# A change to a kernel

A Trainium2 kernel in raw Bass. Each change is traced through the code before it is run; then its result is given, and at the end why.

## The inputs

From the reference program:

~~~python
D_MODEL = 1024
BATCH = 1
SEQ = 256
DEPTH = 1
CHUNK = 64
Q_BLOCK = 128
EPS = 1e-6
FOX_HEADS = 8
FOX_HEAD_DIM = 64
FOX_WIDTH = FOX_HEADS * FOX_HEAD_DIM
GDN_HEADS = 4
GDN_HEAD_DIM = 128
GDN_WIDTH = GDN_HEADS * GDN_HEAD_DIM
CONV_WIDTH = 4
MIX_WIDTH = FOX_WIDTH + GDN_WIDTH
IN_SPLITS = (FOX_WIDTH, FOX_WIDTH, FOX_WIDTH, FOX_HEADS,
             GDN_WIDTH, GDN_WIDTH, GDN_WIDTH,
             GDN_HEADS, GDN_HEADS, GDN_WIDTH)
IN_WIDTH = 3 * FOX_WIDTH + FOX_HEADS + 4 * GDN_WIDTH + 2 * GDN_HEADS
MEM_LEN = 256
XA_HEADS = 4
XA_HEAD_DIM = D_MODEL // XA_HEADS
N_EXPERTS = 32
TOP_K = 4
D_EXPERT = D_MODEL
SWIGLU_LIMIT = 7.0
SWIGLU_ALPHA = 1.702
kernel_name = "hybrid_fox_gdn_xattn_moe_block"
_drawn_inputs = setup_inputs
def setup_inputs(seed: int = 0) -> dict:
    key = jax.random.key(seed)
    ks = jax.random.split(key, 32)
    L, D, F, E = DEPTH, D_MODEL, D_EXPERT, N_EXPERTS
    def nrm(k, shape, scale):
        return jax.random.normal(k, shape, jnp.float32) * scale
    def gain(k, shape):
        return 1.0 + 0.02 * jax.random.normal(k, shape, jnp.float32)
    dt = jnp.exp(jax.random.uniform(ks[9], (L, GDN_HEADS), jnp.float32, math.log(1e-3), math.log(1e-1)))
    return {
        "x": nrm(ks[0], (BATCH, SEQ, D), 1.0),
        "mem": nrm(ks[1], (BATCH, MEM_LEN, D), 1.0),
        "mix_norm": gain(ks[2], (L, D)),
        "w_in": nrm(ks[3], (L, D, IN_WIDTH), D ** -0.5),
        "b_forget": 3.0 + nrm(ks[4], (L, FOX_HEADS), 1.0),
        "fox_q_gain": gain(ks[5], (L, FOX_HEAD_DIM)),
        "fox_k_gain": gain(ks[6], (L, FOX_HEAD_DIM)),
        "fox_out_gain": gain(ks[7], (L, FOX_HEADS, FOX_HEAD_DIM)),
        "gdn_conv_w": nrm(ks[8], (L, 3 * GDN_WIDTH, CONV_WIDTH), CONV_WIDTH ** -0.5),
        "gdn_a_log": jnp.log(jax.random.uniform(ks[10], (L, GDN_HEADS), jnp.float32, 1.0, 16.0)),
        "gdn_dt_bias": dt + jnp.log(-jnp.expm1(-dt)),
        "gdn_out_gain": gain(ks[11], (L, GDN_HEAD_DIM)),
        "w_out": nrm(ks[12], (L, MIX_WIDTH, D), MIX_WIDTH ** -0.5),
        "xattn_norm": gain(ks[13], (L, D)),
        "mem_norm": gain(ks[14], (L, D)),
        "w_xq": nrm(ks[15], (L, D, D), D ** -0.5),
        "w_xkv": nrm(ks[16], (L, D, 2 * D), D ** -0.5),
        "xq_gain": gain(ks[17], (L, XA_HEAD_DIM)),
        "xk_gain": gain(ks[18], (L, XA_HEAD_DIM)),
        "w_xo": nrm(ks[19], (L, D, D), D ** -0.5),
        "moe_norm": gain(ks[20], (L, D)),
        "w_router": nrm(ks[21], (L, D, E), D ** -0.5),
        "b_router": nrm(ks[22], (L, E), 0.01),
        "w_gate_up": nrm(ks[23], (L, E, D, 2 * F), D ** -0.5),
        "b_gate_up": nrm(ks[24], (L, E, 2 * F), 0.01),
        "w_down": nrm(ks[25], (L, E, F, D), F ** -0.5),
        "b_down": nrm(ks[26], (L, E, D), 0.01),
    }
def setup_inputs(seed=0):
    import zlib
    import numpy as np
    out = dict(_drawn_inputs(seed))
    spreads = {}
    factors = {'gdn_out_gain': 2.936,
     'xattn_norm': 5.588,
     'mem_norm': 4.444,
     'xq_gain': 3.614,
     'xk_gain': 8.0,
     'b_gate_up': 42.085,
     'b_down': 48.46,
     'moe_norm': 5.89,
     'b_router': 8.0}
    for name, (base, spread) in spreads.items():
        noise = np.random.default_rng([zlib.crc32(name.encode()), seed]).standard_normal(out[name].shape)
        drawn = base * np.exp(spread * noise) if base else spread * noise
        out[name] = __import__('jax').numpy.asarray(drawn.astype(out[name].dtype))
    for name, factor in factors.items():
        out[name] = (out[name] * factor).astype(out[name].dtype)
    return out
~~~

## The kernel

This version passes the check below. Parts that the changes do not touch are left out, as marked.

~~~python
from contextlib import ExitStack
import concourse.bass as bass
from concourse import mybir
F32 = mybir.dt.float32
I32 = mybir.dt.int32
ALU = mybir.AluOpType
ACT = mybir.ActivationFunctionType
AX = mybir.AxisListType
P = 128
T = 256
TB = T // P
D = 1024
KD = D // P
EPS = 1e-6
FH, FD = 8, 64
GH, GD = 4, 128
CONV = 4
CHUNK = 64
XH, XD = 4, 256
NE, TOPK = 32, 4
# ... lines 21 to 30 left out
WIDE = 512
# ... lines 32 to 35 left out
PRE_FILLS = 17
JOB_FILLS = 12
def layer_kernel(nc, x, mem, mix_norm, w_in, b_forget, fox_q_gain, fox_k_gain, fox_out_gain,
# ... lines 39 to 42 left out
    with ctx:
        def sb(name, shape, dt=F32):
            return ctx.enter_context(nc.sbuf_tensor(name, shape, dt))
        def sem(name):
            return ctx.enter_context(nc.semaphore(name))
        ring = sb("ring", [P, OWN * SLOT])
        xs = sb("xs", [P, TB, D])
        hn = sb("hn", [P, TB, D])
        hT = sb("hT", [P, KD, T])
        mixT = sb("mixT", [P, KD, T])
        kvx = sb("kvx", [P, 4096])
        early = sb("early", [P, 4096])
        work = sb("work", [P, 7936])
        ident = sb("ident", [P, P])
        prefix = sb("prefix", [P, P])
        ones = sb("ones", [P, P])
        cprefix = sb("cprefix", [P, P])
        cones = sb("cones", [P, P])
# ... lines 61 to 66 left out
        fqk_gain = sb("fqk_gain", [P, 2])
        fout_gain = sb("fout_gain", [P, 4])
        gout_gain = sb("gout_gain", [P, 1])
        conv_w = sb("conv_w", [P, 12, CONV])
        gate_b = sb("gate_b", [P, 12])
        alog = sb("alog", [P, GH])
        brt = sb("brt", [P, NE])
        x_gain = sb("x_gain", [P, 2, 2])
        wsm = sb("wsm", [P, KD, 16])
        wr = sb("wr", [P, KD, NE])
        ss = sb("ss", [P, 8])
        rs = sb("rs", [P, 8])
# ... lines 79 to 90 left out
        frs = sb("frs", [P, TB, FH])
        grs = sb("grs", [P, TB, GH])
        xmx = sb("xmx", [P, XH, 2])
        xsum = sb("xsum", [P, XH, 2])
# ... lines 95 to 104 left out
        eps = sb("eps", [P, 1])
        flag = sb("flag", [P, 1], I32)
        ps = [ctx.enter_context(nc.psum_tensor(f"ps{i}", [P, WIDE], F32)) for i in range(8)]
        def cut(buf, base, *shape):
            n = 1
            for s in shape:
                n *= s
            v = buf[:, base:base + n]
            if len(shape) == 2:
                v = v.rearrange("p (a b) -> p a b", a=shape[0])
            if len(shape) == 3:
                v = v.rearrange("p (a b c) -> p a b c", a=shape[0], b=shape[1])
            return v
        kxT = cut(kvx, 0, KD, T)
        vx = cut(kvx, 2048, TB, D)
        mn = cut(early, 0, TB, D)
        mT = cut(early, 2048, KD, T)
        kbn = cut(early, 0, TB, GH, P)
        vb = cut(early, 1024, TB, GH, P)
        fqT = cut(work, 0, 4, T)
        fqz = mixT[:, :, :]
        fkT = cut(work, 1024, 4, T)
# ... lines 127 to 132 left out
        rn = cut(work, 7424, 2, T)
        G0 = PRE * SLOT
        raw = cut(ring, G0, 12, T + CONV - 1 + 1)
        cv = cut(ring, G0 + 3120, 12, T)
# ... lines 137 to 141 left out
        dec = cut(ring, G0 + 8240, TB, GH, P)
        AT = cut(ring, G0 + 9264, TB, GH, P)
        qkT = cut(ring, G0 + 10288, TB, GH, P)
        assert 11312 <= (OWN - PRE) * SLOT
        ATl = [cut(work, 0, TB, GH, P), cut(work, 1024, TB, GH, P)]
# ... lines 147 to 152 left out
        Sd = cut(ring, G0 + 512, GH, P)
# ... lines 154 to 161 stand in the diff
        uS = cut(work, 3072, 2, WIDE)
# ... lines 163 to 173 left out
        free = [sem(f"free{i}") for i in range(8)]
        s_mem, s_x = sem("mem_loaded"), [sem(f"x_loaded{tb}") for tb in range(TB)]
        s_par, s_par2 = sem("params_loaded"), sem("gate_weights_loaded")
        s_bgu = sem("expert_bias_loaded")
        s_const = sem("constants_built")
# ... lines 179 to 182 left out
        s_raw, s_sq, s_nrm = sem("projection_copied"), sem("squared"), sem("head_normed")
# ... lines 184 to 188 left out
        s_conv, s_silu = sem("conv_done"), sem("silu_done")
        s_garg, s_dec, s_kop, s_AT = (sem(n) for n in (
            "decay_argument", "decays_done", "gdn_operands", "gdn_matrices"))
# ... lines 192 to 194 left out
        s_xm, s_xe, s_xp, s_xpt, s_xo = (sem(n) for n in (
            "xattn_max", "xattn_exp", "xattn_probs", "xattn_probs_turned", "xattn_out"))
# ... lines 197 to 201 left out
        j_g, j_u, j_sg, j_a, j_T, j_aT = (sem(n) for n in (
            "job_gate", "job_up", "job_sigmoid", "job_act", "job_act_turn", "job_act_turned"))
        j_D, j_y, j_sc, j_add, j_ga, j_ct = (sem(n) for n in (
            "job_down", "job_rows_out", "job_scattered", "job_added", "job_gather", "job_weights_turn"))
        j_t = sem("job_product")
# ... lines 207 to 213 stand in the diff
        def plan(name, bank):
            turn[name] = (bank, uses[bank])
            uses[bank] += 1
        rot = [0]
        def plan_next(*names):
            for n in names:
                plan(n, rot[0] % 8)
                rot[0] += 1
        plan_next(*[f"xT{i}" for i in range(4)])
# ... lines 223 to 229 stand in the diff
                    plan(f"fcum{h // 2}", 6 + h // 2 % 2)
# ... lines 231 to 233 left out
        plan("fo0", 4)
# ... lines 235 to 248 stand in the diff
                        plan(f"Y{n}_{tb}", 2 + tb)
# ... lines 250 to 262 left out
        rot[0] = 0
# ... lines 264 to 278 stand in the diff
        plan_next("lg0", "lg1")
# ... lines 280 to 285 left out
        def into(pe, name):
            bank, before = turn[name]
            if before:
                pe.wait_ge(free[bank], before)
            return ps[bank]
        def filled(ins, name):
            ins.then_inc(full[turn[name][0]], 1)
        def bank_of(eng, name):
            bank, before = turn[name]
            eng.wait_ge(full[bank], before + 1)
            return ps[bank]
        def read(ins, name):
            ins.then_inc(free[turn[name][0]], 1)
# ... lines 299 to 319 left out
        def pre_w(pe, f):
            pe.wait_ge(landed[f % PRE], 16 * (f // PRE + 1))
            return slot(f % PRE).rearrange("p (k n) -> p k n", k=KD)
        def full_of(name):
            return full[turn[name][0]], turn[name][1] + 1
        def free_of(name):
            return free[turn[name][0]], turn[name][1] + 1
# ... lines 327 to 340 left out
        def _(sp):
            def pre_fill(f):
                if f >= PRE:
                    sp.wait_ge(*full_of(last_bank[f - PRE]))
                sp.dma_start(slot(f % PRE).rearrange("p (k n) -> p k n", k=KD), pre_fills[f]).then_inc(landed[f % PRE], 16)
# ... lines 346 to 363 left out
            def store(jobs):
                for n in range(2):
# ... lines 366 to 375 stand in the diff
                expert_fill(0, 0, m, 0, fresh=True)
            for f in range(PRE_FILLS - 3, PRE_FILLS):
                pre_fill(f)
            for m, name in ((6, "vx3"), (2, "qx3"), (7, f"xO{XH - 1}"), (0, "xo1"), (1, "xo3")):
                sp.wait_ge(*full_of(name))
# ... lines 381 to 403 left out
        def _(pool):
# ... lines 405 to 439 left out
            for n in range(len(LEVELS)):
                if n == 2:
                    pool.wait_ge(s_T0, 2)
                for tb in range(TB):
                    if n == 0:
                        pool.wait_ge(s_fo, TB)
                        pool.wait_ge(*free_of(f"kk{tb}"))
                        pool.wait_ge(*free_of(f"fT{tb}"))
                    if n >= 2:
                        pool.wait_ge(*full_of(f"X{n - 2}_{tb}"))
                    pool.tensor_tensor(ATl[n % 2][:, tb, :, :], AT[:, tb, :, :],
# ... lines 451 to 485 stand in the diff
                    for s, v in arrived[tb]:
                        act.wait_ge(s, v)
                    c = slice(cols + tb, cols + tb + 1)
# ... lines 489 to 506 stand in the diff
                        s, v = sq_read[i]
                        act.wait_ge(s, v)
                    act.wait_ge(s_raw, raws + i + 1)
                    ins = act.activation(sq[:, 2 * (i % 2):2 * (i % 2) + 2, :], b, ACT.Square)
                    read(ins, f"{name}{i}")
            act.wait_ge(s_gv, 2)
            act.wait_ge(*free_of("gate0"))
            act.wait_ge(*free_of("gate1"))
            link(act.activation(gabs[:, :, :], gv[:, :, 0:12], ACT.Abs))
            link(act.activation(gabs[:, :, :], gabs[:, :, :], ACT.Exp, scale=-1.0))
            act.activation(gln[:, :, :], gabs[:, :, :], ACT.Ln, bias=1.0).then_inc(s_gln, 1)
# ... lines 518 to 527 stand in the diff
                b = bank_of(act, f"fv{i}")
                read(act.activation(fv[:, i, :], b[:, :], ACT.Copy), f"fv{i}")
            for h in range(FH + 1):
                if h < FH:
# ... lines 532 to 534 left out
                    act.activation(fP[:, h % 2, 0:P], fS[:, h % 2, 0:P], ACT.Exp, bias=fmx[:, h, 0:1],
                                   accum_out=fsum[:, h, 0:1]).then_inc(s_fp, 1)
                    act.activation(fP[:, h % 2, P:3 * P], fS[:, h % 2, P:3 * P], ACT.Exp, bias=fmx[:, h, 1:2],
                                   accum_out=fsum[:, h, 1:2]).then_inc(s_fp, 1)
                if h >= 1:
# ... lines 540 to 542 left out
                    ins = act.activation(fPT[:, (h - 1) % 2, :], b[:, 0:3 * P], ACT.Copy)
# ... lines 544 to 550 stand in the diff
            for tb in range(TB):
                act.wait_ge(s_garg, 2 + tb)
# ... lines 553 to 581 stand in the diff
                    if n >= 2:
                        act.wait_ge(*full_of(f"YT{n - 1}_{tb}"))
# ... lines 584 to 592 left out
            for tb in range(TB):
# ... lines 594 to 627 stand in the diff
                act.activation(rt[:, tb, 3, :], lg[:, tb, :], ACT.Exp, bias=rcol[:, tb, 3:4]).then_inc(s_re, 1)
# ... lines 629 to 657 left out
        def _(dve):
            V = nc.vector
            steps = [0]
            def link(ins):
                steps[0] += 1
                ins.then_inc(s_dv, 1)
                dve.wait_ge(s_dv, steps[0])
            rooted = [0]
            def root_wait():
                rooted[0] += 1
                dve.wait_ge(s_root, rooted[0])
            def norm_rows(src, dst, cols, blocks=range(TB)):
# ... lines 670 to 676 stand in the diff
                    q, tb = i % 2, i // 2
# ... lines 678 to 685 left out
            dve.wait_ge(s_par, 16 * 14)
            for tb in range(TB):
                b = bank_of(dve, f"gate{tb}")
# ... lines 689 to 697 stand in the diff
                    ins = V.scalar_tensor_tensor(d, d, gain[c], r, ALU.mult, ALU.mult)
                    if c == tiles - 1:
                        ins.then_inc(s_nrm, 1)
                        dve.wait_ge(s_nrm, root)
# ... lines 702 to 711 left out
            V.reciprocal(beta[:, :, :], beta[:, :, :]).then_inc(s_nlf, 1)
# ... lines 713 to 720 stand in the diff
                    ins = V.scalar_tensor_tensor(d, fqT[r, 2 * i:2 * i + 2, :], fqk_gain[r, 0:1], rn[r, :, :],
                                                 ALU.mult, ALU.mult)
                    if half:
                        ins.then_inc(s_nrm, 1)
                        dve.wait_ge(s_nrm, i + 1)
# ... lines 726 to 757 left out
            for tb in range(TB):
# ... lines 759 to 761 left out
                dve.wait_ge(free[turn[f"fo{tb}"][0]], turn[f"fo{tb}"][1] + 1)
                if tb == 0:
                    dve.wait_ge(*full_of("fks1"))
# ... lines 765 to 771 stand in the diff
                read(V.tensor_copy(gcum[:, tb, :, :], b[:, 0:2 * GH].rearrange("p (a h) -> p a h", a=2)), f"GS{tb}")
                dve.wait_ge(free[turn[f"GS{tb}"][0]], turn[f"GS{tb}"][1] + 1)
            V.tensor_tensor(sc4[:, :, 2, :], gcum[:, :, 1, :], gcum[:, :, 0, :], ALU.subtract).then_inc(s_garg, 1)
            for tb in range(TB):
                b = bank_of(dve, f"GB{tb}")
                for h in range(GH):
                    ins = V.scalar_tensor_tensor(dec[:, tb, h, :], b[:, P * h:P * h + P], gcum[:, tb, 0, h:h + 1],
                                                 dmask[:, :], ALU.subtract, ALU.add)
                    if h < GH - 1:
                        link(ins)
                    else:
                        ins.then_inc(s_garg, 1)
            for i in range(12):
                if i % 2 == 0:
                    dve.wait_ge(free[turn[f"gr{i // 2}"][0]], turn[f"gr{i // 2}"][1] + 1)
                link(V.tensor_scalar(cv[:, i, :], raw[:, i, 0:T], conv_w[:, i, 0:1], None, ALU.mult))
                for c in range(1, CONV):
                    ins = V.scalar_tensor_tensor(cv[:, i, :], raw[:, i, c:c + T], conv_w[:, i, c:c + 1], cv[:, i, :],
                                                 ALU.mult, ALU.add)
                    if c < CONV - 1:
                        link(ins)
                    else:
                        ins.then_inc(s_conv, 1)
            for tb in range(TB):
                dve.wait_ge(s_dec, 3 + tb)
                b = bank_of(dve, f"bB{tb}")[:, :].rearrange("p (h c) -> p h c", h=GH)
                read(V.tensor_tensor(AT[:, tb, :, :], b, dec[:, tb, :, :], ALU.mult), f"bB{tb}")
            for i in range(4):
                head_norm("gs", i, cv, [GD ** -0.5 if i < 2 else 1.0], 1, 5 + i)
            for tb in range(TB):
# ... lines 802 to 804 left out
            for tb in range(TB):
                dve.wait_ge(*free_of(f"bB{tb}"))
# ... lines 807 to 817 left out
            for tb in range(TB):
                b = bank_of(dve, f"qk{tb}")[:, :].rearrange("p (h c) -> p h c", h=GH)
                read(V.tensor_tensor(qkT[:, tb, :, :], b, dec[:, tb, :, :], ALU.mult), f"qk{tb}")
# ... lines 821 to 827 stand in the diff
                dve.wait_ge(s_lvl, tb + 1)
# ... lines 829 to 834 stand in the diff
                        b = bank_of(dve, f"Y{n}_{tb}")[:, :].rearrange("p (h c) -> p h c", h=GH)
                        dve.wait_ge(*free_of(f"X0_{tb}" if n == 1 else f"Y{n - 1}_{tb}"))
# ... lines 837 to 843 left out
            for c in range(4):
# ... lines 845 to 847 left out
                if c < 3:
                    b = bank_of(dve, f"S{c}")[:, :].rearrange("p (h d) -> p h d", h=GH)
                    if c:
# ... lines 851 to 853 left out
                        dve.wait_ge(*(full_of(f"go{tb}") if c % 2 else (s_os, c // 2 + 1)))
# ... lines 855 to 857 left out
            for tb in range(TB):
# ... lines 859 to 865 stand in the diff
                dve.wait_ge(free[turn[f"go{tb}"][0]], turn[f"go{tb}"][1] + 1)
# ... lines 867 to 871 left out
            def residual(name, banks=range(4)):
                for i in banks:
                    b = bank_of(dve, f"{name}{i}")
                    n0 = WIDE * (i // 2)
                    dst = xs[:, i % 2, n0:n0 + WIDE]
                    read(V.tensor_tensor(dst, dst, b[:, :], ALU.add), f"{name}{i}")
                for i in banks:
                    dve.wait_ge(*free_of(f"{name}{i}"))
            residual("wo")
            norm_rows(xs, hn, 0)
# ... lines 882 to 899 stand in the diff
# ... lines 900 to 1008 left out
        def _(pe):
            M = nc.tensor
            def turn_rows(src, name, ready, banks=range(4)):
                for i in banks:
# ... lines 1013 to 1015 left out
                    for k in range(4):
# ... lines 1017 to 1024 stand in the diff
                            ins = M.matmul(b[:, T * c:T * c + T], w[:, k, P * (2 * i + c):P * (2 * i + c) + P], rhsT[:, k, :],
                                           start=(k == 0), stop=(k == KD - 1))
                    filled(ins, f"{name}{i0 + i}")
# ... lines 1028 to 1032 left out
            def evacuated(name):
                pe.wait_ge(*free_of(name))
# ... lines 1035 to 1044 left out
            def sumsq(name, src, i, width):
                b = into(pe, f"{name}{i}")
                q = sq[:, 2 * (i % 2):2 * (i % 2) + 2, :].rearrange("p a t -> p (a t)")
                if width == 1:
                    M.matmul(b[:, 0:T], ones[:, :], q[:, 0:T], start=True, stop=False)
                    ins = M.matmul(b[:, 0:T], ones[:, :], q[:, T:2 * T], start=False, stop=True)
                else:
                    ins = M.matmul(b[:, :], src[:, :], q, start=True, stop=True)
# ... lines 1053 to 1069 stand in the diff
            w = pre_w(pe, 2)
# ... lines 1071 to 1113 left out
            for name, src, rhs in (("GB", gg, cprefix), ("bB", beta, ident)):
                for tb in range(TB):
                    b = into(pe, f"{name}{tb}")
                    for h in range(GH):
# ... lines 1118 to 1128 stand in the diff
            for tb in range(TB):
# ... lines 1130 to 1147 left out
            for tb in range(TB):
                for name, src in (("ktok", gk), ("vtok", gvT)):
                    b = into(pe, f"{name}{tb}")
                    for h in range(GH):
# ... lines 1152 to 1167 stand in the diff
                    if n == 1:
# ... lines 1169 to 1261 left out
                values_part(1, tb, 0, KD)
# ... lines 1263 to 1303 stand in the diff
            token_bank(w, mixT, "xo0", 0)
# ... lines 1305 to 1470 left out
~~~

## The check

Each version is built for the chip and then run in the instruction-level simulator with its race detector on. The run must end, and the outputs must be finite and agree with the reference within bounds. A version can fail by a data race, a semaphore race, a deadlock, NaN or inf, wrong values, a read of memory that it has not written, or a refusal by the build. The simulator fills memory that was never written with NaN and refuses most reads of bytes that still belong to an earlier tile.

## Change 1, to the kernel above

~~~diff
--- before.py
+++ after.py
@@ -154,8 +154,8 @@
         go = cut(ring, G0 + 1024, TB, GH * GD)
         gsq = cut(ring, G0 + 2048, 1, GH * GD)
         qxT = cut(work, 0, KD, T)
-        xP = cut(work, 2048, 2, 2 * T)
-        xPT = cut(work, 3072, 2, 2 * T)
+        xP = cut(work, 2048, XH, 2 * T)
+        xPT = cut(work, 4096, 2, 2 * T)
         hgT = cut(work, 0, KD, P)
         actT = cut(work, 1024, KF, P)
         gS = cut(work, 2048, 2, WIDE)
@@ -207,7 +207,7 @@
         s_pv, s_os, s_T0, s_bdn = (sem(n) for n in (
             "fox_values_used", "gdn_state_read", "inverse_start", "down_bias_loaded"))
         s_ident, s_gain = sem("identity_built"), sem("norm_gains_loaded")
-        s_arg, s_root = sem("root_argument"), sem("root_taken")
+        s_arg, s_ln, s_root = sem("root_argument"), sem("logarithm_taken"), sem("inverse_root_taken")
         s_out = sem("stored")
         turn = {}
         uses = [0] * 8
@@ -223,7 +223,7 @@
         plan_next("gate0", "gate1")
         plan_next("fq0", "fq1")
         plan_next(*[f"mT{i}" for i in range(4)])
-        plan_next("fk0", "fk1", "cumT0", "cumT1", "fqs0", "fqs1", "fks0", "fks1", "fv0", "fv1")
+        plan_next("fqs0", "fqs1", "fk0", "fk1", "cumT0", "cumT1", "fks0", "fks1", "fv0", "fv1")
         for h in range(FH + 2):
             if h < FH:
                 if h % 2 == 0:
@@ -235,14 +235,15 @@
         plan("fo1", 5)
         rot[0] = 0
         plan_next("GS0", "GS1", "GB0", "GB1", "bB0", "bB1")
-        plan_next(*[f"gr{i}" for i in range(6)])
-        plan_next(*[f"gs{i}" for i in range(4)])
+        plan_next(*[f"gr{i}" for i in range(5)])
+        plan_next("gs0", "gs1", "gr5", "gs2", "gs3")
         plan_next("z0", "z1", "fT0", "fT1", "kx0", "kx1")
         plan_next("kk0", "kk1", "ktok0", "vtok0", "ktok1", "vtok1", "qk0", "qk1")
-        plan_next("kx2", "kx3", "kxs0", "kxs1", "kxs2", "kxs3")
+        plan_next("kxs0", "kxs1", "X0_0", "X0_1", "kx2", "kx3", "kxs2", "kxs3")
         for n in range(len(LEVELS)):
-            plan(f"X{n}_0", 0)
-            plan(f"X{n}_1", 1)
+            if n:
+                plan(f"X{n}_0", 0)
+                plan(f"X{n}_1", 1)
             if n > 0:
                 for tb in range(TB):
                     if n < len(LEVELS) - 1:
@@ -264,15 +265,11 @@
         plan_next(*[f"wo{i}" for i in range(4)])
         plan_next("vx2", "vx3")
         plan_next(*[f"h2T{i}" for i in range(4)])
-        plan_next(*[f"qx{i}" for i in range(4)])
-        plan_next(*[f"qxs{i}" for i in range(4)])
-        for h in range(XH + 2):
-            if h < XH:
-                plan(f"xS{h}", h % 2)
-            if 1 <= h <= XH:
-                plan(f"xPT{h - 1}", 2 + (h - 1) % 2)
-            if 2 <= h:
-                plan(f"xO{h - 2}", 4 + (h - 2) % 2)
+        plan_next("qx0", "qx1", "qx2", "qxs0", "qxs1", "qx3", "qxs2", "qxs3")
+        for h in range(XH):
+            plan(f"xS{h}", (0, 1, 6, 7)[h])
+            plan(f"xPT{h}", 2 + h % 2)
+            plan(f"xO{h}", 4 + h % 2)
         rot[0] = 0
         plan_next(*[f"xo{i}" for i in range(4)])
         plan_next(*[f"h3T{i}" for i in range(4)])
@@ -366,10 +363,28 @@
                     sp.wait_ge(j_add, 4 * jobs - 2 + 2 * n)
                     c = slice(WIDE * n, WIDE * n + WIDE)
                     sp.dma_start(out_v[:, :, c], xs[:, :, c]).then_inc(s_out, 16)
-            for f in range(PRE_FILLS - 3):
-                if f == 0:
-                    for tb in range(TB):
-                        sp.wait_ge(s_x[tb], 16)
+            def load(dst, src, s=s_par):
+                sp.dma_start(dst, src, allow_slow_non_contiguous=True).then_inc(s, 16)
+            for tb in range(TB):
+                load(xs[:, tb, :], x[0, P * tb:P * tb + P, :], s_x[tb])
+            for tb in range(TB):
+                sp.wait_ge(s_x[tb], 16)
+            pre_fill(0)
+            load(mn, mem[0].rearrange("(t p) d -> p t d", p=P), s_mem)
+            for i, g in enumerate((fox_q_gain, fox_k_gain)):
+                load(fqk_gain[0:FD, i:i + 1], g[0].rearrange("(p o) -> p o", o=1))
+                load(fqk_gain[FD:P, i:i + 1], g[0].rearrange("(p o) -> p o", o=1))
+            load(fout_gain[:, :], fox_out_gain[0].rearrange("(j a) d -> (a d) j", a=2))
+            load(gout_gain[:, :], gdn_out_gain[0].rearrange("(p o) -> p o", o=1))
+            load(conv_w[:, :, :], gdn_conv_w[0].rearrange("(j p) k -> p j k", p=P))
+            load(gate_b[:, 0:FH], b_forget[0:1, :].to_broadcast([P, FH]))
+            load(gate_b[:, FH:12], gdn_dt_bias[0:1, :].to_broadcast([P, GH]))
+            load(alog[:, :], gdn_a_log[0:1, :].to_broadcast([P, GH]))
+            load(brt[:, :], b_router[0:1, :].to_broadcast([P, NE]))
+            for i, g in enumerate((xq_gain, xk_gain)):
+                load(x_gain[:, i, :], g[0].rearrange("(j p) -> p j", p=P))
+            load(wr[:, :, :], w_router[0].rearrange("(p k) n -> p k n", k=KD))
+            for f in range(1, PRE_FILLS - 3):
                 pre_fill(f)
             sp.wait_ge(*free_of("gT1"))
             for m in range(PRE, OWN):
@@ -451,35 +466,28 @@
                                        lmask[:, n:n + 1, :].to_broadcast([P, GH, P]), ALU.mult).then_inc(s_lvl, 1)
         @block.scalar
         def _(act):
-            def load(dst, src, s=s_par):
+            def load(dst, src, s):
                 act.dma_start(dst, src, allow_slow_non_contiguous=True).then_inc(s, 16)
-            for tb in range(TB):
-                load(xs[:, tb, :], x[0, P * tb:P * tb + P, :], s_x[tb])
             for i, g in enumerate((mix_norm, mem_norm, xattn_norm, moe_norm)):
                 load(gains[:, i, :], g[0].rearrange("(p k) -> p k", k=KD), s_gain)
             load(wsm[:, :, 0:8], w_in_v[:, :, FF:FF + 8], s_par2)
             load(wsm[:, :, 8:16], w_in_v[:, :, GA:GA + 8], s_par2)
-            load(mn, mem[0].rearrange("(t p) d -> p t d", p=P), s_mem)
-            for i, g in enumerate((fox_q_gain, fox_k_gain)):
-                load(fqk_gain[0:FD, i:i + 1], g[0].rearrange("(p o) -> p o", o=1))
-                load(fqk_gain[FD:P, i:i + 1], g[0].rearrange("(p o) -> p o", o=1))
-            load(fout_gain[:, :], fox_out_gain[0].rearrange("(j a) d -> (a d) j", a=2))
-            load(gout_gain[:, :], gdn_out_gain[0].rearrange("(p o) -> p o", o=1))
-            load(conv_w[:, :, :], gdn_conv_w[0].rearrange("(j p) k -> p j k", p=P))
-            load(gate_b[:, 0:FH], b_forget[0:1, :].to_broadcast([P, FH]))
-            load(gate_b[:, FH:12], gdn_dt_bias[0:1, :].to_broadcast([P, GH]))
-            load(alog[:, :], gdn_a_log[0:1, :].to_broadcast([P, GH]))
-            load(brt[:, :], b_router[0:1, :].to_broadcast([P, NE]))
-            for i, g in enumerate((xq_gain, xk_gain)):
-                load(x_gain[:, i, :], g[0].rearrange("(j p) -> p j", p=P))
-            load(wr[:, :, :], w_router[0].rearrange("(p k) n -> p k n", k=KD))
             steps = [0]
             def link(ins):
                 steps[0] += 1
                 ins.then_inc(s_ac, 1)
                 act.wait_ge(s_ac, steps[0])
-            def root(dst, src, n):
-                return act.activation(dst, src, ACT.Sqrt, scale=1.0 / n, bias=eps[:, 0:1])
+            powers = [0]
+            def inverse_root(dst, src, n, name=None):
+                ins = act.activation(dst, src, ACT.Ln, scale=1.0 / n, bias=eps[:, 0:1])
+                if name:
+                    read(ins, name)
+                    act.wait_ge(*free_of(name))
+                else:
+                    ins.then_inc(s_ln, 1)
+                    powers[0] += 1
+                    act.wait_ge(s_ln, powers[0])
+                act.activation(dst, dst, ACT.Exp, scale=-0.5).then_inc(s_root, 1)
             squares = [0]
             def root_mean_squares(src, junk, cols, arrived):
                 for tb in range(TB):
@@ -489,18 +497,19 @@
                     act.activation(junk[:, tb, :], src[:, tb, :], ACT.Square, accum_out=ss[:, c]).then_inc(s_ss, 1)
                     squares[0] += 1
                     act.wait_ge(s_ss, squares[0])
-                    root(rs[:, c], ss[:, c], D).then_inc(s_root, 1)
+                    inverse_root(rs[:, c], ss[:, c], D)
             def head_roots(name, i, n, before, tiles=2):
                 b = bank_of(act, f"{name}{i}")
-                if before:
+                if before > 0:
                     act.wait_ge(s_nrm, before)
-                read(root(rn[:, 0:tiles, :], b[:, 0:tiles * T].rearrange("p (a t) -> p a t", a=tiles), n), f"{name}{i}")
+                r = rn[:, :, :] if tiles == 2 else rn[:, i % 2:i % 2 + 1, :]
+                inverse_root(r, b[:, 0:tiles * T].rearrange("p (a t) -> p a t", a=tiles), n, f"{name}{i}")
             act.wait_ge(s_ident, 1)
             junk = cut(kvx, 0, TB, D)
             root_mean_squares(xs, junk, 2, [[(s_x[tb], 16)] for tb in range(TB)])
             root_mean_squares(mn, junk, 0, [[(s_mem, 16)], []])
-            def project(name, dst, n, sq_read, raws):
-                for i in range(n):
+            def project(name, dst, banks, sq_read, raws):
+                for i in banks:
                     b = bank_of(act, f"{name}{i}")[:, :].rearrange("p (a t) -> p a t", a=2)
                     act.activation(dst[:, 2 * i:2 * i + 2, :], b, ACT.Copy).then_inc(s_raw, 1)
                     if sq_read[i] is not None:
@@ -518,10 +527,10 @@
             act.activation(beta[:, :, :], gv[:, :, 12:16], ACT.Exp, scale=-1.0).then_inc(s_gln, 1)
             act.wait_ge(s_par, 16 * 14)
             act.activation(ea[:, :], alog[:, :], ACT.Exp).then_inc(s_gln, 1)
-            project("fq", fqT, 2, [None, None], 0)
-            project("fk", fkT, 2, [full_of("fqs0"), full_of("fqs1")], 2)
+            project("fq", fqT, range(2), [None, None], 0)
             for i in range(2):
                 head_roots("fqs", i, FD, i)
+            project("fk", fkT, range(2), [full_of("fqs0"), full_of("fqs1")], 2)
             for i in range(2):
                 head_roots("fks", i, FD, 2 + i)
             for i in range(2):
@@ -544,7 +553,7 @@
                     read(ins, f"fPT{h - 1}")
             for tb in range(TB):
                 act.wait_ge(s_arg, tb + 1)
-                root(frs[:, tb, :], frs[:, tb, :], FD).then_inc(s_root, 1)
+                inverse_root(frs[:, tb, :], frs[:, tb, :], FD)
             act.wait_ge(s_garg, 1)
             act.activation(sc4[:, :, 0, :], gcum[:, :, 0, :], ACT.Exp).then_inc(s_dec, 1)
             act.activation(sc4[:, :, 2, :], sc4[:, :, 2, :], ACT.Exp).then_inc(s_dec, 1)
@@ -553,29 +562,35 @@
                 b = bank_of(act, f"GB{tb}")
                 read(act.activation(expG[:, tb, :, :], b[:, :].rearrange("p (h c) -> p h c", h=GH), ACT.Exp), f"GB{tb}")
                 act.activation(dec[:, tb, :, :], dec[:, tb, :, :], ACT.Exp).then_inc(s_dec, 1)
-            for i in range(6):
+            def raw_in(i):
                 b = bank_of(act, f"gr{i}")[:, :].rearrange("p (a t) -> p a t", a=2)
                 read(act.activation(raw[:, 2 * i:2 * i + 2, CONV - 1:CONV - 1 + T], b, ACT.Copy), f"gr{i}")
-            for i in range(2):
+            def silu(i):
                 act.wait_ge(s_conv, 4 * i + 4)
                 act.activation(cv[:, 4 * i:4 * i + 4, :], cv[:, 4 * i:4 * i + 4, :], ACT.Silu).then_inc(s_silu, 1)
             for i in range(4):
-                act.wait_ge(s_silu, i // 2 + 1)
+                raw_in(i)
+            for i in range(4):
+                if i % 2 == 0:
+                    silu(i // 2)
+                    act.wait_ge(s_silu, i // 2 + 1)
                 if i == 0:
                     act.wait_ge(s_fo, TB)
                 if i >= 2:
                     act.wait_ge(*full_of(f"gs{i - 2}"))
                 act.activation(sq[:, 2 * (i % 2):2 * (i % 2) + 2, :], cv[:, 2 * i:2 * i + 2, :], ACT.Square).then_inc(s_sq, 1)
-            act.wait_ge(s_conv, 12)
-            act.activation(cv[:, 8:12, :], cv[:, 8:12, :], ACT.Silu).then_inc(s_silu, 1)
+                if i % 2:
+                    raw_in(4 + i // 2)
             for i in range(4):
                 head_roots("gs", i, 1.0, 4 + i)
+            silu(2)
             for i in range(2):
                 b = bank_of(act, f"z{i}")
                 read(act.activation(zs[:, i, :], b[:, :], ACT.Silu), f"z{i}")
-            project("kx", kxT, 4, [full_of("gs2"), full_of("gs3"), full_of("kxs0"), full_of("kxs1")], 4)
-            for i in range(4):
-                head_roots("kxs", i, XD, 8 + i, tiles=1)
+            for i0 in (0, 2):
+                project("kx", kxT, range(i0, i0 + 2), [full_of("gs2"), full_of("gs3"), full_of("kxs0"), full_of("kxs1")], 4)
+                for i in (i0, i0 + 1):
+                    head_roots("kxs", i, XD, 8 + i - 1, tiles=1)
             for n in range(1, len(LEVELS)):
                 for tb in range(TB):
                     b = bank_of(act, f"X{n}_{tb}")
@@ -594,34 +609,44 @@
                 b = bank_of(act, f"go{tb}")
                 act.activation(gsq[:, 0, :], b[:, :], ACT.Square).then_inc(s_gsq, 1)
                 act.wait_ge(s_gsq, 2 * tb + 2)
-                root(grs[:, tb, :], grs[:, tb, :], GD).then_inc(s_root, 1)
+                inverse_root(grs[:, tb, :], grs[:, tb, :], GD)
             root_mean_squares(xs, cut(work, 0, TB, D), 0, [[free_of(f"wo{tb}"), free_of(f"wo{2 + tb}")] for tb in range(TB)])
             memory_values(2)
             memory_values(3)
-            project("qx", qxT, 4, [full_of("kxs2"), full_of("kxs3"), full_of("qxs0"), full_of("qxs1")], 8)
+            qx_read = [full_of("kxs2"), full_of("kxs3"), full_of("qxs0"), full_of("qxs1")]
+            project("qx", qxT, range(2), qx_read, 8)
             for i in range(4):
-                head_roots("qxs", i, XD, 12 + i, tiles=1)
-            for h in range(XH + 2):
-                if h < XH:
-                    act.wait_ge(s_xm, h + 1)
-                    b = bank_of(act, f"xS{h}")[:, :].rearrange("p (a t) -> p a t", a=2)
-                    if h >= 2:
-                        act.wait_ge(*full_of(f"xPT{h - 2}"))
-                    for qb in range(2):
-                        ins = act.activation(xP[:, h % 2, T * qb:T * qb + T], b[:, qb, :], ACT.Exp, scale=XD ** -0.5,
-                                             bias=xmx[:, h, qb:qb + 1], accum_out=xsum[:, h, qb:qb + 1])
-                        if qb:
-                            read(ins, f"xS{h}")
-                        else:
-                            ins.then_inc(s_xe, 1)
-                if 1 <= h <= XH:
-                    b = bank_of(act, f"xPT{h - 1}")
-                    if h >= 3:
-                        act.wait_ge(*full_of(f"xO{h - 3}"))
-                    read(act.activation(xPT[:, (h - 1) % 2, :], b[:, :], ACT.Copy), f"xPT{h - 1}")
+                if i < 2:
+                    head_roots("qxs", i, XD, 12 + i - 1, tiles=1)
+                    project("qx", qxT, [2 + i], qx_read, 8)
+            for i in range(2, 4):
+                head_roots("qxs", i, XD, 12 + i - 1, tiles=1)
+            def exps(h):
+                act.wait_ge(s_xm, h + 1)
+                b = bank_of(act, f"xS{h}")[:, :].rearrange("p (a t) -> p a t", a=2)
+                for qb in range(2):
+                    ins = act.activation(xP[:, h, T * qb:T * qb + T], b[:, qb, :], ACT.Exp, scale=XD ** -0.5,
+                                         bias=xmx[:, h, qb:qb + 1], accum_out=xsum[:, h, qb:qb + 1])
+                    if qb:
+                        read(ins, f"xS{h}")
+                    else:
+                        ins.then_inc(s_xe, 1)
+            def turned_probs(h):
+                b = bank_of(act, f"xPT{h}")
                 if h >= 2:
-                    b = bank_of(act, f"xO{h - 2}")[:, :].rearrange("p (a t) -> p a t", a=2)
-                    read(act.activation(mixT[:, 2 * (h - 2):2 * (h - 2) + 2, :], b, ACT.Copy), f"xO{h - 2}")
+                    act.wait_ge(*full_of(f"xO{h - 2}"))
+                read(act.activation(xPT[:, h % 2, :], b[:, :], ACT.Copy), f"xPT{h}")
+            def outputs(h):
+                b = bank_of(act, f"xO{h}")[:, :].rearrange("p (a t) -> p a t", a=2)
+                read(act.activation(mixT[:, 2 * h:2 * h + 2, :], b, ACT.Copy), f"xO{h}")
+            for step, h in (("S", 0), ("S", 1), ("S", 2), ("T", 0), ("S", 3), ("T", 1), ("O", 0), ("T", 2), ("O", 1),
+                            ("T", 3), ("O", 2), ("O", 3)):
+                if step == "S":
+                    exps(h)
+                elif step == "T":
+                    turned_probs(h)
+                else:
+                    outputs(h)
             root_mean_squares(xs, cut(work, 2048, TB, D), 4, [[free_of(f"xo{tb}"), free_of(f"xo{2 + tb}")] for tb in range(TB)])
             for tb in range(TB):
                 act.wait_ge(s_lg, tb + 1)
@@ -670,7 +695,6 @@
                 for tb in blocks:
                     root_wait()
                     r = rs[:, cols + tb:cols + tb + 1]
-                    link(V.reciprocal(r, r))
                     V.tensor_scalar(dst[:, tb, :], src[:, tb, :], r, None, ALU.mult).then_inc(s_hn, 1)
             def turned(name, dst, gain, banks=range(4)):
                 for i in banks:
@@ -689,9 +713,8 @@
                 V.tensor_tensor(gv[:, tb, 0:12], b[:, 0:12], gate_b[:, :], ALU.add).then_inc(s_gv, 1)
                 read(V.tensor_copy(gv[:, tb, 12:16], b[:, 12:16]), f"gate{tb}")
             def head_norm(name, i, dst, gain, tiles, root):
-                dve.wait_ge(*free_of(f"{name}{i}"))
-                r = rn[:, 0:2 // tiles, :]
-                link(V.reciprocal(r, r))
+                root_wait()
+                r = rn[:, :, :] if tiles == 1 else rn[:, i % 2:i % 2 + 1, :]
                 for c in range(tiles):
                     n = 2 // tiles
                     d = dst[:, 2 * i + c:2 * i + c + n, :]
@@ -713,8 +736,7 @@
             dve.wait_ge(s_nlf, 2)
             turned("mT", mT, 1)
             for i in range(2):
-                dve.wait_ge(*free_of(f"fqs{i}"))
-                link(V.reciprocal(rn[:, :, :], rn[:, :, :]))
+                root_wait()
                 for half in range(2):
                     r = slice(FD * half, FD * half + FD)
                     d = fqz.rearrange("p (t a) n -> p t a n", a=2)[r, 2 * i:2 * i + 2, half, :]
@@ -765,7 +787,6 @@
                 link(V.tensor_tensor(fsq.rearrange("p (h d) -> p h d", h=FH), o, o, ALU.mult))
                 V.tensor_reduce(frs[:, tb, :], fsq.rearrange("p (h d) -> p h d", h=FH), AX.X, ALU.add).then_inc(s_arg, 1)
                 root_wait()
-                link(V.reciprocal(frs[:, tb, :], frs[:, tb, :]))
                 V.tensor_tensor(o, o, frs[:, tb, :].unsqueeze(2).to_broadcast([P, FH, FD]), ALU.mult).then_inc(s_fo, 1)
             for tb in range(TB):
                 b = bank_of(dve, f"GS{tb}")
@@ -821,7 +842,7 @@
             for tb in range(TB):
                 V.tensor_tensor(qd[:, :, P * tb:P * tb + P], gq[:, :, P * tb:P * tb + P], expG[:, tb, :, :],
                                 ALU.mult).then_inc(s_kop, 1)
-            for i in range(4):
+            def key_norms(i):
                 head_norm("kxs", i, kxT, [x_gain[:, 1, c:c + 1] for c in range(2)], 2, 9 + i)
             idb = ident[:, :].unsqueeze(1).to_broadcast([P, GH, P])
             for tb in range(TB):
@@ -829,6 +850,8 @@
                 V.tensor_tensor(TiT[:, tb, :, :], idb, ATl[0][:, tb, :, :], ALU.subtract).then_inc(s_T0, 1)
                 b = bank_of(dve, f"X0_{tb}")[:, :].rearrange("p (h c) -> p h c", h=GH)
                 read(V.tensor_tensor(Ti[:, tb, :, :], idb, b, ALU.subtract), f"X0_{tb}")
+            for i in range(4):
+                key_norms(i)
             for n in range(1, len(LEVELS)):
                 for tb in range(TB):
                     if n < len(LEVELS) - 1:
@@ -859,7 +882,6 @@
                 dve.wait_ge(s_gsq, 2 * tb + 1)
                 V.tensor_reduce(grs[:, tb, :], gsq[:, 0, :].rearrange("p (h d) -> p h d", h=GH), AX.X, ALU.add).then_inc(s_gsq, 1)
                 root_wait()
-                link(V.reciprocal(grs[:, tb, :], grs[:, tb, :]))
                 b = bank_of(dve, f"go{tb}")[:, :].rearrange("p (h d) -> p h d", h=GH)
                 g = go[:, tb, :].rearrange("p (h d) -> p h d", h=GH)
                 read(V.tensor_tensor(g, b, grs[:, tb, :].unsqueeze(2).to_broadcast([P, GH, GD]), ALU.mult), f"go{tb}")
@@ -882,18 +904,24 @@
             turned("h2T", hT, 2)
             for i in range(4):
                 head_norm("qxs", i, qxT, [x_gain[:, 0, c:c + 1] for c in range(2)], 2, 13 + i)
-            for h in range(XH + 1):
-                if h < XH:
-                    b = bank_of(dve, f"xS{h}")[:, :].rearrange("p (a t) -> p a t", a=2)
-                    link(V.tensor_reduce(xmx[:, h, :], b, AX.X, ALU.max))
-                    V.tensor_scalar(xmx[:, h, :], xmx[:, h, :], -(XD ** -0.5), None, ALU.mult).then_inc(s_xm, 1)
-                if h:
-                    g = h - 1
-                    dve.wait_ge(s_xe, g + 1)
-                    dve.wait_ge(free[turn[f"xS{g}"][0]], turn[f"xS{g}"][1] + 1)
-                    link(V.reciprocal(xsum[:, g, :], xsum[:, g, :]))
-                    pv = xP[:, g % 2, :].rearrange("p (a t) -> p a t", a=2)
-                    V.tensor_tensor(pv, pv, xsum[:, g, :].unsqueeze(2).to_broadcast([P, 2, T]), ALU.mult).then_inc(s_xp, 1)
+            def row_max(h):
+                b = bank_of(dve, f"xS{h}")[:, :].rearrange("p (a t) -> p a t", a=2)
+                link(V.tensor_reduce(xmx[:, h, :], b, AX.X, ALU.max))
+                V.tensor_scalar(xmx[:, h, :], xmx[:, h, :], -(XD ** -0.5), None, ALU.mult).then_inc(s_xm, 1)
+            def over_sums(h):
+                dve.wait_ge(s_xe, h + 1)
+                dve.wait_ge(*free_of(f"xS{h}"))
+                link(V.reciprocal(xsum[:, h, :], xsum[:, h, :]))
+                pv = xP[:, h, :].rearrange("p (a t) -> p a t", a=2)
+                V.tensor_tensor(pv, pv, xsum[:, h, :].unsqueeze(2).to_broadcast([P, 2, T]), ALU.mult).then_inc(s_xp, 1)
+            row_max(0)
+            row_max(1)
+            over_sums(0)
+            row_max(2)
+            over_sums(1)
+            row_max(3)
+            over_sums(2)
+            over_sums(3)
             residual("xo", range(3))
             norm_rows(xs, hn, 4, [0])
             turned("h3T", hT, 3, range(2))
@@ -1017,8 +1045,8 @@
                         ins = M.transpose(b[:, P * k:P * k + P],
                                           src[:, tb, :].rearrange("p (d k) -> p k d", k=KD)[:, 4 * q + k, :], ident[:, :])
                     filled(ins, f"{name}{i}")
-            def channel_banks(w, rhsT, name, i0=0):
-                for i in range(2):
+            def channel_banks(w, rhsT, name, i0=0, banks=range(2)):
+                for i in banks:
                     b = into(pe, f"{name}{i0 + i}")
                     for c in range(2):
                         for k in range(KD):
@@ -1053,17 +1081,17 @@
                 filled(ins, f"{name}{i}")
             channel_banks(pre_w(pe, 0), hT, "fq")
             turn_rows(mn, "mT", 3)
+            pe.wait_ge(s_const, 1)
+            for i in range(2):
+                evacuated(f"fq{i}")
+                sumsq("fqs", cones, i, 2)
             channel_banks(pre_w(pe, 1), hT, "fk")
-            pe.wait_ge(s_const, 1)
             pe.wait_ge(s_nlf, 2)
             b = into(pe, "cumT0")
             filled(M.matmul(b[:, 0:FH], prefix[:, :], nlf[:, 0, :], start=True, stop=True), "cumT0")
             b = into(pe, "cumT1")
             M.matmul(b[:, 0:FH], ones[:, :], nlf[:, 0, :], start=True, stop=False)
             filled(M.matmul(b[:, 0:FH], prefix[:, :], nlf[:, 1, :], start=False, stop=True), "cumT1")
-            for i in range(2):
-                evacuated(f"fq{i}")
-                sumsq("fqs", cones, i, 2)
             for i in range(2):
                 evacuated(f"fk{i}")
                 sumsq("fks", cones, i, 2)
@@ -1118,11 +1146,14 @@
                         ins = M.matmul(b[:, P * h:P * h + P], src[:, tb, h:h + 1].to_broadcast([P, P]), rhs[:, :],
                                        start=True, stop=True)
                     filled(ins, f"{name}{tb}")
-            for c in range(3):
+            for c in range(2):
                 channel_banks(pre_w(pe, 3 + c), hT, "gr", 2 * c)
-            for i in range(4):
-                pe.wait_ge(s_sq, i + 1)
-                sumsq("gs", ones, i, 2)
+            w = pre_w(pe, 5)
+            for half in range(2):
+                channel_banks(w, hT, "gr", 4, [half])
+                for i in (2 * half, 2 * half + 1):
+                    pe.wait_ge(s_sq, i + 1)
+                    sumsq("gs", ones, i, 2)
             w = pre_w(pe, 6)
             for tb in range(TB):
                 token_bank(w, hT, f"z{tb}", tb)
@@ -1152,16 +1183,19 @@
                         ins = M.transpose(b[:, P * h:P * h + P], src[:, h, P * tb:P * tb + P], ident[:, :])
                     filled(ins, f"{name}{tb}")
             key_products("qk", gq)
-            channel_banks(pre_w(pe, 8), mT, "kx", 2)
-            for i in range(4):
+            for i in range(2):
                 evacuated(f"kx{i}")
                 sumsq("kxs", ones, i, 1)
             for tb in range(TB):
                 pe.wait_ge(s_lvl, tb + 1)
                 b = into(pe, f"X0_{tb}")
                 for h in range(GH):
-                    ins = M.matmul(b[:, P * h:P * h + P], ATl[0][:, tb, h, :], ident[:, :], start=True, stop=True)
+                    ins = M.transpose(b[:, P * h:P * h + P], ATl[0][:, tb, h, :], ident[:, :])
                 filled(ins, f"X0_{tb}")
+            channel_banks(pre_w(pe, 8), mT, "kx", 2)
+            for i in range(2, 4):
+                evacuated(f"kx{i}")
+                sumsq("kxs", ones, i, 1)
             for n in range(1, len(LEVELS)):
                 for tb in range(TB):
                     pe.wait_ge(s_lvl, 2 * n + tb + 1)
@@ -1263,41 +1297,51 @@
             turn_rows(hn, "h2T", 5)
             for i in range(4):
                 evacuated(f"h2T{i}")
-            for c in range(2):
-                channel_banks(pre_w(pe, 13 + c), hT, "qx", 2 * c)
-                for i in (2 * c, 2 * c + 1):
+            channel_banks(pre_w(pe, 13), hT, "qx")
+            w = pre_w(pe, 14)
+            for half in range(2):
+                channel_banks(w, hT, "qx", 2, [half])
+                for i in (0, 1) if half == 0 else (2, 3):
                     evacuated(f"qx{i}")
                     sumsq("qxs", ones, i, 1)
-            pe.wait_ge(s_nrm, 16)
-            for h in range(XH + 2):
-                if h < XH:
-                    b = into(pe, f"xS{h}")
+            def scores(h):
+                pe.wait_ge(s_nrm, 13 + h)
+                b = into(pe, f"xS{h}")
+                for qb in range(2):
+                    for c in range(2):
+                        ins = M.matmul(b[:, T * qb:T * qb + T], qxT[:, 2 * h + c, P * qb:P * qb + P], kxT[:, 2 * h + c, :],
+                                       start=(c == 0), stop=(c == 1))
+                filled(ins, f"xS{h}")
+            def turn_probs(h):
+                pe.wait_ge(s_xp, h + 1)
+                b = into(pe, f"xPT{h}")
+                for mb in range(2):
                     for qb in range(2):
-                        for c in range(2):
-                            ins = M.matmul(b[:, T * qb:T * qb + T], qxT[:, 2 * h + c, P * qb:P * qb + P], kxT[:, 2 * h + c, :],
-                                           start=(c == 0), stop=(c == 1))
-                    filled(ins, f"xS{h}")
-                if 1 <= h <= XH:
-                    g = h - 1
-                    pe.wait_ge(s_xp, h)
-                    b = into(pe, f"xPT{g}")
+                        ins = M.transpose(b[:, T * mb + P * qb:T * mb + P * qb + P],
+                                          xP[:, h, T * qb + P * mb:T * qb + P * mb + P], ident[:, :])
+                filled(ins, f"xPT{h}")
+            def weighted_values(h):
+                evacuated(f"xPT{h}")
+                b = into(pe, f"xO{h}")
+                for c in range(2):
                     for mb in range(2):
-                        for qb in range(2):
-                            ins = M.transpose(b[:, T * mb + P * qb:T * mb + P * qb + P],
-                                              xP[:, g % 2, T * qb + P * mb:T * qb + P * mb + P], ident[:, :])
-                    filled(ins, f"xPT{g}")
-                if h >= 2:
-                    g = h - 2
-                    if g == 0:
-                        evacuated("vx2")
-                        evacuated("vx3")
-                    evacuated(f"xPT{g}")
-                    b = into(pe, f"xO{g}")
-                    for c in range(2):
-                        for mb in range(2):
-                            ins = M.matmul(b[:, T * c:T * c + T], vx[:, mb, XD * g + P * c:XD * g + P * c + P],
-                                           xPT[:, g % 2, T * mb:T * mb + T], start=(mb == 0), stop=(mb == 1))
-                    filled(ins, f"xO{g}")
+                        ins = M.matmul(b[:, T * c:T * c + T], vx[:, mb, XD * h + P * c:XD * h + P * c + P],
+                                       xPT[:, h % 2, T * mb:T * mb + T], start=(mb == 0), stop=(mb == 1))
+                filled(ins, f"xO{h}")
+            evacuated("vx2")
+            evacuated("vx3")
+            scores(0)
+            scores(1)
+            scores(2)
+            turn_probs(0)
+            scores(3)
+            turn_probs(1)
+            weighted_values(0)
+            turn_probs(2)
+            weighted_values(1)
+            turn_probs(3)
+            weighted_values(2)
+            weighted_values(3)
             for g in range(XH):
                 evacuated(f"xO{g}")
             w = pre_w(pe, 15)
~~~

### Trace

1. Hunks in order.
- Views: xP grows to 4 heads (work 2048..4095), xPT moves to work 4096..5119.
- Semaphores: s_ln is added and s_root renamed.
- Plans: fqs before fk; gr5 after gs1; X0 before kx2; qx and qxs interleaved; xS on banks 0, 1, 6, 7.
- SP: takes x, mem and 14 parameter loads. ACT loses them.
- ACT: inverse_root = Ln, then Exp with scale -0.5. Per-bank order changes for fk, gr, gs, kx, qx and cross attention.
- DVE: reciprocals dropped, root_wait in head_norm, X0 reads before key_norms, row_max/over_sums split out.
- PE: fqs before fk; gr4, gs0, gs1, gr5, gs2, gs3; kxs0/1 and X0 before kx2; X0 by transpose; qx halves; attention as functions.

2. Space and loads. xPT ends at 5120 of 7936, and xP ends at 4096 where xPT starts. The s_par loads on SP: 4 + 1 + 1 + 1 + 2 + 1 + 1 + 2 + 1 = 14, and the readers wait `16 * 14`. The x loads still increment s_x[tb] and mem increments s_mem. Both are issued before anything SP waits for from another engine, since `sp.wait_ge(s_x[tb], 16)` needs only the DMA itself.

3. Inverse root. The named path has the Ln increment free[bank], then `act.wait_ge(*free_of(name))`, then the Exp increments s_root. The unnamed path waits on s_ln with its own count. Both order Exp after Ln on the same engine. ACT emits roots as x 2, mem 2, fqs 2, fks 2, frs 2, gs 4, kxs 4, grs 2, xs 2, qxs 4, then 2. DVE consumes in the same order where printed. The DVE read of raw fqT is covered, since ACT waited on s_raw before the Square.

4. Is rn reused too early? s_nrm counts fqs 1-2, fks 3-4, gs 5-8, kxs 9-12, qxs 13-16. kxs_i writes rn[i % 2] after s_nrm >= 7 + i, so kxs2 waits 9 = kxs0, which is right. For kxs0 the wait is 7, although gs3 (count 8) reads both halves. ACT first needs kxs0's bank full, and PE fills it after kk and qk on normalized keys. PE's wait for those keys is in left-out lines, so this closes if that wait is for gs3's norm; the product needs those keys.

5. First reordered banks. The counter gives xT 0-3, gate 4-5, fq 6-7, mT 0-3, fqs 4-5, fk 6-7, cumT 0-1, fks 2-3, fv 4-5. PE issues in that order. ACT runs project fq, roots fqs, project fk. fk's Square waits for fqs full, which PE fills before fk. `pe.wait_ge(s_const, 1)` now precedes the use of cones. No cycle here.

6. GDN banks. After `rot[0] = 0`: GS0 0, GS1 1, GB0 2, GB1 3, bB0 4, bB1 5, gr0 6, gr1 7, gr2 0, gr3 1, gr4 2, gs0 3, gs1 4, gr5 5, gs2 6, gs3 7. The old plan put gr5 on bank 3 (after GB1, read by ACT) and gs0, gs1 on 4 and 5. So gs1 now follows bB0 in bank 4, and gr5 follows bB1 in bank 5.

7. Who frees bB0 and bB1? Only DVE: `read(V.tensor_tensor(AT[:, tb, :, :], b, dec[:, tb, :, :], ALU.mult), f"bB{tb}")`. That loop stands after the whole `for i in range(12)` convolution loop, and no hunk moves it. Inside the loop at i = 0 DVE waits for gr0 free, at i = 8 for gr4 free, and at i = 10 for gr5 free: `dve.wait_ge(free[turn[f"gr{i // 2}"][0]], turn[f"gr{i // 2}"][1] + 1)`.

8. PE by hand. gr0 to gr3 fill. half = 0 fills gr4 in bank 2 (GB0 freed by ACT). It then waits s_sq 1 and fills gs0 in bank 3 (GB1 freed by ACT), then waits s_sq 2, and `into(pe, "gs1")` waits until free[4] includes bB0. half = 1, which would fill gr5, comes only after that.

9. ACT by hand. raw_in(0..3), silu(0) at s_conv 4 (convs 0-3, available), Squares 0 and 1, then raw_in(4) from gr4. silu(1) waits s_conv 8, available. Square 2 waits for full gs0, which is met. Square 3 waits for `full_of("gs1")`, never met; even without that, raw_in(5) waits for gr5.

10. DVE by hand. Convs 0 to 9 finish, s_conv = 10. At i = 10 it waits for gr5 to be evacuated. So gs1 on PE waits for bB0 on DVE, DVE waits for gr5's evacuation, and PE issues gr5 after gs1. Can free[4] reach its value by other means? `before` counts every earlier use of bank 4 and each turn is released once, so bB0's release is needed. The cycle stands. gr5 alone closes a second one: its bank 5 needs bB1 freed, and that too follows conv 10.

11. Remaining places, briefly. kxs0 6, kxs1 7, X0 0-1, kx2 2, kx3 3, kxs2 4, kxs3 5 match PE's order. qx0, qx1, qx2, qxs0, qxs1, qx3, qxs2, qxs3 match too. Cross attention: xPT(2) on ACT waits xO0 full, and PE issues xO0 before turn_probs(2). `outputs(0)` comes before `turned_probs(2)` on ACT and frees bank 4 for xO2. xP has one region per head, so no reuse wait is missing. The X0 transpose with identity writes fp32 to PSUM, which is legal.

12. Weighing. The rn question at kxs0 lies later in the program and probably closes. The wait circle over banks 4 and 5 holds on every schedule and comes in the GDN projection, before any output. The forecast is a hang there: PE at gs1, DVE at conv 10, ACT at Square 3.

Verdict before the run: it deadlocks (chance of passing: 3 in 100).

### Result

The version deadlocked.

~~~text
DeadlockException: Deadlock detected!
simulate(): machine quiescent with 50 timeline(s) still parked — deadlock:
  core 0 I-1515: parked on SemWait { wait: SyncWait { sync_type: semaphore, id: 129, ant_name: Some("free5"), wait_mode: sem_ge_imm, wait_value: Some(6), wait_reg: None }, receive_overhead_ns: 7 }
  core 0 I-2879: parked on SemWait { wait: SyncWait { sync_type: semaphore, id: 128, ant_name: Some("free4"), wait_mode: sem_ge_imm, wait_value: Some(5), wait_reg: None }, receive_overhead_ns: 29 }
[cut]
~~~

## Trying a fix

Step 10's cycle fits the message, which is cut: free4 >= 5 is likely PE before gs1, needing bB0 freed, and free5 >= 6 DVE awaiting gr5's evacuation. DVE must free bB0 and bB1 before its convolutions; this keeps the change's interleaving and bank plan.

~~~diff
--- before.py
+++ after.py
@@ -803,4 +803,8 @@
                     else:
                         ins.then_inc(s_garg, 1)
+            for tb in range(TB):
+                dve.wait_ge(s_dec, 3 + tb)
+                b = bank_of(dve, f"bB{tb}")[:, :].rearrange("p (h c) -> p h c", h=GH)
+                read(V.tensor_tensor(AT[:, tb, :, :], b, dec[:, tb, :, :], ALU.mult), f"bB{tb}")
             for i in range(12):
                 if i % 2 == 0:
@@ -814,8 +818,4 @@
                     else:
                         ins.then_inc(s_conv, 1)
-            for tb in range(TB):
-                dve.wait_ge(s_dec, 3 + tb)
-                b = bank_of(dve, f"bB{tb}")[:, :].rearrange("p (h c) -> p h c", h=GH)
-                read(V.tensor_tensor(AT[:, tb, :, :], b, dec[:, tb, :, :], ALU.mult), f"bB{tb}")
             for i in range(4):
                 head_norm("gs", i, cv, [GD ** -0.5 if i < 2 else 1.0], 1, 5 + i)
~~~

ACT raises s_dec to 4 before raw_in(0), and PE fills both bB banks before gr0, so the moved loop waits for nothing later. gs1 and gr5 then get their banks, and DVE reaches conv 10. No count changes. AT is written earlier, which could meet an unseen alias in left-out lines. The remaining risk is a hidden fault later, such as rn at kxs0 or the regrown xP and xPT; most of those orders close by hand. Chance of passing: 82 in 100.

The patched version passed the check.

The run confirms that both waits are met and that the earlier AT writes raise no race in the simulator; the patched version was not run on a chip. The patch cures the fault and keeps the bank plan. "DVE must free bB0 and bB1 before its convolutions" is too strong: before convolution 10 is enough, as convolutions 0 to 9 need only gr0 to gr4. All twelve now follow the two multiplications into AT. The s_dec waits hardly add an order, since convolution 0 already waits for gr0's evacuation, which stands on ACT after the activations that raise s_dec to 4.

## Why change 1 failed

An engine's stream cannot pass its own unmet wait; the rule comes from the code's semaphores, and the Trainium skill's page on debugging hangs names unsatisfiable waits as a hang cause. Before the change gr5 followed GB1 on bank 3, GB1 being freed by ACT, and PE filled every gr bank before any gs. A chip would hang too (not run).

The trace in hindsight. The forecast of the deadlock was right. Step 10 decided it, on the banks of step 6 and the issue orders of steps 7 to 9. Step 4 left kxs0's reuse of the first half of rn to PE waits in left-out lines. The failing run does not settle it; the patched version keeps the same wait on s_nrm >= 7 and its run raised nothing. That pass also supports the checks of steps 2, 3, 5 and 11 in the simulator.

To carry over. When a change reorders rotating PSUM bank turns, list each bank's previous turn and the place where its reader stands in its own engine's stream, and check that this reader does not first wait, directly or through another engine, for something the blocked engine issues later.
